# A change to a kernel

A Trainium2 kernel in Tile. Each change is traced through the code before it is run; then its result is given, and at the end why.

## The inputs

From the reference program:

~~~python
D_MODEL = 1024
BATCH = 1
SEQ = 512
DEPTH = 2
N_MEM = 256
NORM_EPS = 1e-6
NEG_INF = -1e30
ATTN_BLOCK = 128
LRU_WIDTH = 1024
LRU_BLOCKS = 16
LRU_BLOCK_DIM = LRU_WIDTH // LRU_BLOCKS
CONV_WIDTH = 4
LRU_C = 8.0
LRU_A_MIN = 0.9
LRU_A_MAX = 0.999
DIL_GROUPS = ((128, 1), (512, 4), (2048, 16))
DIL_HEADS = 4
DIL_HEAD_DIM = 128
DIL_WIDTH = DIL_HEADS * DIL_HEAD_DIM
DIL_QKV = len(DIL_GROUPS) * DIL_WIDTH
MEM_HEADS = 4
MEM_HEAD_DIM = 64
MEM_WIDTH = MEM_HEADS * MEM_HEAD_DIM
NSA_HEADS = 16
NSA_KV_GROUPS = 2
NSA_HEADS_PER_GROUP = NSA_HEADS // NSA_KV_GROUPS
NSA_HEAD_DIM = 64
NSA_WIDTH = NSA_HEADS * NSA_HEAD_DIM
NSA_KV = NSA_KV_GROUPS * NSA_HEAD_DIM
CMP_BLOCK = 32
CMP_STRIDE = 16
SLC_BLOCK = 64
SLC_TOP_N = 8
WIN_SIZE = 512
PHI_HIDDEN = 256
SEL_FORCE = 1e6
N_EVEN = (DEPTH + 1) // 2
N_ODD = DEPTH // 2
HAWK_IN_SPLITS = (LRU_WIDTH, LRU_WIDTH, DIL_QKV, DIL_QKV, DIL_QKV, DIL_WIDTH, MEM_WIDTH, MEM_WIDTH)
HAWK_IN = sum(HAWK_IN_SPLITS)
MEM_LEN = 256
def setup_inputs(seed=0):
    out = dict(first_inputs(seed))
    for name, value in second_inputs(seed + 1).items():
        if name != "x":
            out[name + "_2"] = value
    return out
def setup_inputs(seed=0):
    import zlib
    import numpy as np
    out = dict(_drawn_inputs(seed))
    spreads = {}
    factors = {'hawk_norm': 5.693,
     'hawk_gate_a_b': 8.0,
     'hawk_gate_x_b': 8.0,
     'hawk_mem_norm': 8.0,
     'nsa_norm': 7.273,
     'nsa_pe_k': 8.0,
     'nsa_pe_v': 2.949,
     'nsa_mem_norm': 8.0,
     'mem_2': 3.609,
     'lambda_q1_2': 4.649,
     'lambda_k1_2': 4.924,
     'lambda_q2_2': 8.0,
     'lambda_k2_2': 6.804,
     'diff_subln_g_2': 38.924,
     'w_mem_kv_2': 3.529,
     'w_br_mem_2': 3.528,
     'router_bias_2': 6.895}
    for name, (base, spread) in spreads.items():
        noise = np.random.default_rng([zlib.crc32(name.encode()), seed]).standard_normal(out[name].shape)
        drawn = base * np.exp(spread * noise) if base else spread * noise
        out[name] = __import__('jax').numpy.asarray(drawn.astype(out[name].dtype))
    for name, factor in factors.items():
        out[name] = (out[name] * factor).astype(out[name].dtype)
    return out
~~~

## The kernel

This version passes the check below. Parts that the changes do not touch are left out, as marked.

~~~python
import math
from contextlib import ExitStack, contextmanager
import concourse.bass as bass
import concourse.tile as tile
from concourse import mybir
from concourse.masks import make_identity
F32 = mybir.dt.float32
F32R = mybir.dt.float32r
BF16 = mybir.dt.bfloat16
I32 = mybir.dt.int32
AF = mybir.ActivationFunctionType
OP = mybir.AluOpType
AX = mybir.AxisListType
PSUM = bass.MemoryType.PSUM
DRAM = bass.MemoryType.DRAM
P = 128
T = 512
D = 1024
BIG = 1e30
INV_FREQ = [
    1.0, 0.7498942017555237, 0.5623413324356079, 0.4216965138912201, 0.3162277638912201,
    0.23713737726211548, 0.17782793939113617, 0.1333521455526352, 0.10000000149011612,
# ... lines 23 to 28 left out
ALPHA = 4.0 ** 0.25
N_OV = 7
RAW = 6, 2
ORDER = (0, 2, 1, 2, 0, 2, 2, 1, 2, 0, 2, 1)
SLOTS = (16 + N_OV) * P
T2 = (26, 30, 45, 26)
def slopes(n):
    return [float(2.0 ** (-8.0 * (i + 1) / n)) for i in range(n)]
class K:
    def __init__(self, tc, I, es):
        self.tc, self.nc, self.I = tc, tc.nc, I
        pool = lambda name, bufs=1, **kw: es.enter_context(tc.tile_pool(name=name, bufs=bufs, **kw))
        self.cp = pool("const")
        self.wp = pool("work")
        self.dp = pool("dram", space=DRAM)
        self.n = 0
        self.later = []
    @contextmanager
    def phase(self, name, t2, e=0, r=0, pj=3, ps=2, pt=2, po=1):
        old = getattr(self, "ph", None), getattr(self, "pp", None), getattr(self, "bufs", None)
        self.bufs = {"t2": t2, "e": e, "r": r, "pj": pj, "ps": ps, "pt": pt, "po": po}
        with self.tc.tile_pool(name=name, bufs=1) as self.ph:
            with self.tc.tile_pool(name=name + "p", bufs=1, space=PSUM) as self.pp:
                yield
        self.ph, self.pp, self.bufs = old
    def t2(self, dt=F32, name="t"):
        return self.ph.tile([P, 512], dt, name=name, tag="t2", bufs=self.bufs["t2"])
    def rt(self, name="r", dt=F32):
        return self.ph.tile([P, 512], dt, name=name, tag="r", bufs=self.bufs["r"])
    def et(self, name="e", dt=F32):
        return self.ph.tile([P, 1280], dt, name=name, tag="e", bufs=self.bufs["e"])
    def xt(self):
        t = self.wp.tile([P, 2, 512], F32R, name="x", tag="xt", bufs=8)
        return t[:, 0], t[:, 1]
    def x2(self):
        return [self.t2(F32, "x") for _ in range(2)]
    def small(self, shape, dt=F32, name="s", bufs=3):
        return self.ph.tile([P] + list(shape), dt, name=name, tag=name, bufs=bufs)
    def pj(self, name="pj"):
        return self.pp.tile([P, 512], F32, name=name, tag="pj", bufs=self.bufs["pj"])
    def ps(self, name="ps"):
        return self.pp.tile([P, 512], F32, name=name, tag="ps", bufs=self.bufs["ps"])
    def pt(self, name="pt"):
        return self.pp.tile([P, 512], F32, name=name, tag="pt", bufs=self.bufs["pt"])
    def po(self, name="po"):
        return self.pp.tile([P, 512], F32, name=name, tag="po", bufs=self.bufs["po"])
    def hi(self, out, src, scale=1.0, bias=None):
        if bias is not None or not isinstance(scale, float):
            self.nc.scalar.activation(out, src, AF.Identity, bias=0.0 if bias is None else bias, scale=scale)
        elif scale == 1.0:
            self.nc.scalar.copy(out, src)
        else:
            self.nc.scalar.activation(out, src, AF.Copy, scale=scale)
    def lo(self, out, src, h, scale=1.0):
        if isinstance(scale, float) and scale == 1.0:
            self.nc.vector.tensor_tensor(out, src, h.bitcast(F32), op=OP.subtract)
        else:
            self.nc.vector.scalar_tensor_tensor(out, src, scale, h.bitcast(F32), op0=OP.mult, op1=OP.subtract)
    def split(self, src, scale=1.0, name="y"):
        h, l = self.t2(F32R, name + "h"), self.t2(F32R, name + "l")
        n = src.shape[-1]
        self.hi(h[:, :n], src, scale)
        self.lo(l[:, :n], src, h[:, :n], scale)
        return h, l
    def chunk(self, pieces, kt=4):
        raw = self.wp.tile([P, 4, 256], F32, name="wr", tag="wr", bufs=4)
        wh = self.wp.tile([P, 4, 256], F32R, name="wh", tag="wh", bufs=3)
        wl = self.wp.tile([P, 4, 256], F32R, name="wl", tag="wl", bufs=3)
# ... lines 97 to 102 left out
        ins = self.nc.vector.tensor_tensor(wl[:, :kt, :c], raw[:, :kt, :c], wh[:, :kt, :c].bitcast(F32), op=OP.subtract)
# ... lines 104 to 107 left out
    def wcols(self, W, c0, n=256, k0=0, kt=8):
        out = []
        for k in range(0, kt, 4):
            m = min(4, kt - k)
            r0 = (k0 + k) * P
            ws = W if isinstance(W, list) else [(W, c0, n)]
            h, l = self.chunk([w[r0:r0 + m * P, a:a + b] for w, a, b in ws], m)
            out += [(h[:, i], l[:, i]) for i in range(m)]
        return out
    def mm3(self, ps, a, b, first, last):
        mm = self.nc.tensor.matmul
        mm(ps, a[0], b[0], start=first, stop=False)
        mm(ps, a[0], b[1], start=False, stop=False)
        mm(ps, a[1], b[0], start=False, stop=last)
    def fm(self, w, x, n=512, cols=2):
        for j in range(cols):
            ps = self.pj()
            for k in range(len(w)):
                self.mm3(ps[:, :n], [v[:, j * P:(j + 1) * P] for v in w[k]], [v[:, :n] for v in x[k]],
                         k == 0, k == len(w) - 1)
            yield ps
    def tm(self, w, x, tok, ps):
        n = ps.shape[-1]
        for k in range(len(w)):
            self.mm3(ps, [tok(v) for v in x[k]], [v[:, :n] for v in w[k]], k == 0, k == len(w) - 1)
    def tm2(self, w, x, toks, ps):
        n = ps.shape[-1] // len(toks)
        mm = self.nc.tensor.matmul
        for k in range(len(w)):
            for a, tok in enumerate(toks):
                d = ps[:, a * n:(a + 1) * n]
                end = k == len(w) - 1
                mm(d, tok(x[k][0]), w[k][0][:, :n], start=k == 0 and a == 0, stop=False, skip_group_check=True)
                mm(d, tok(x[k][0]), w[k][1][:, :n], start=False, stop=False, skip_group_check=True)
                mm(d, tok(x[k][1]), w[k][0][:, :n], start=False, stop=end, skip_group_check=True)
    def rsqrt(self, y, v, n):
        nc = self.nc
        t = self.small([16], name="rs")[:, :n]
        nc.vector.tensor_scalar(t.bitcast(I32), v.bitcast(I32), 1, None, op0=OP.logical_shift_right)
        nc.vector.tensor_scalar(y.bitcast(I32), t.bitcast(I32), -1.0, float(0x5F3759DF), op0=OP.mult, op1=OP.add)
        for _ in range(3):
            if n == 1:
                nc.vector.scalar_tensor_tensor(t, y, v, y, op0=OP.mult, op1=OP.mult)
            else:
                nc.vector.tensor_tensor(t, y, y, op=OP.mult)
                nc.vector.tensor_tensor(t, t, v, op=OP.mult)
            nc.vector.tensor_scalar(t, t, -0.5, 1.5, op0=OP.mult, op1=OP.add)
            nc.vector.tensor_tensor(y, y, t, op=OP.mult)
    def rms(self, x, eps=1e-6):
        nc = self.nc
        s = self.small([5], name="rms")
        out = self.x2()
        for h in range(2):
            nc.scalar.activation(out[h], x[h], AF.Square, accum_out=s[:, h:h + 1])
        nc.vector.tensor_tensor(s[:, 2:3], s[:, 0:1], s[:, 1:2], op=OP.add)
        nc.vector.tensor_scalar(s[:, 2:3], s[:, 2:3], 1.0 / D, eps, op0=OP.mult, op1=OP.add)
        self.rsqrt(s[:, 3:4], s[:, 2:3], 1)
        for h in range(2):
            nc.vector.tensor_scalar(out[h], x[h], s[:, 3:4], None, op0=OP.mult)
        return out
    def features(self, xs, i0, out, g=None, b=None):
        nc = self.nc
        c = slice(i0 * P, (i0 + 2) * P)
        for k in range(0, 8, 2):
            ps = self.pt()
            for u in range(2):
                f = (k + u) % 4 * P
                for a in range(2):
                    nc.tensor.transpose(ps[:, (2 * u + a) * P:(2 * u + a + 1) * P], xs[a][k // 4][:, f:f + P], self.ident)
            for u in range(2):
                if len(out) < 8:
                    out.append(self.xt())
                h, l = [v[:, c] for v in out[k + u]]
                src = ps[:, u * 256:(u + 1) * 256]
                gk = 1.0 if g is None else g[:, k + u:k + u + 1]
                if b is not None:
                    t = self.t2(F32, "xb")[:, :256]
                    nc.vector.tensor_scalar(t, src, gk, b[:, k + u:k + u + 1], op0=OP.mult, op1=OP.add)
                    self.hi(h, t)
                    self.lo(l, t, h)
                else:
                    self.hi(h, src, gk)
                    self.lo(l, src, h, gk)
    def load_x(self, src, i):
        x = self.x2()
        for h in range(2):
            self.nc.sync.dma_start(x[h], src[i * P:(i + 1) * P, h * 512:(h + 1) * 512])
        return x
    def constants(self):
        nc, I, cp = self.nc, self.I, self.cp
        self.ident = cp.tile([P, P], F32, name="ident")
# ... lines 199 to 206 left out
        for r in rows:
            src = self.ph.tile([P, P], F32, name=f"vrow{len(self.vec)}")
# ... lines 209 to 216 left out
            dst = cp.tile([P, P], F32, name=f"vec{len(self.vec)}")
# ... lines 218 to 222 left out
    def distances(self, causal):
        nc = self.nc
        t = self.ph.tile([P, 896], F32, name="pd")
        if causal:
            nc.gpsimd.memset(t, 0.0)
        else:
            nc.gpsimd.iota(t, pattern=[[-1, 896]], base=384, channel_multiplier=1, allow_small_or_imprecise_dtypes=True)
        nc.gpsimd.affine_select(t, t, pattern=[[-1, 896]], compare_op=OP.is_ge, fill=BIG if causal else 1e3 * BIG,
                                base=384, channel_multiplier=1)
        return t
    def mk(self, name="mk", dt=F32):
        return self.wp.tile([P, 512], dt, name=name, tag="mk", bufs=6)
    def mem_x(self, name, gain, halves=None, pair=None):
        nc = self.nc
        def own():
            t = self.t2(F32R, "mx")
            return t[:, :256], t[:, 256:]
        pair = pair or own
        xs = []
# ... lines 242 to 287 left out
    def dup(self, ps, hs, ls):
        for a in range(2):
            src = ps[a * 64:(a + 1) * 64]
            for b in range(2):
                self.hi(hs[a][b * 64:(b + 1) * 64], src)
            for b in range(2):
                self.lo(ls[a][b * 64:(b + 1) * 64], src, hs[a][a * 64:(a + 1) * 64])
    def qstack(self, ps, scale, n=512):
        out = []
        for a in range(2):
            q = self.t2(F32R, "q2")
            src = ps[a * 64:(a + 1) * 64, :n]
            hh = q[a * 64:(a + 1) * 64, :n]
            sc = scale[a] if isinstance(scale, list) else scale
            self.hi(hh, src, sc)
            self.lo(q[(1 - a) * 64:(2 - a) * 64, :n], src, hh, sc)
            out.append(q)
        return out
    def scores(self, ps, q, kh, kl, i, n):
        mm = self.nc.tensor.matmul
        c = slice(i * P, (i + 1) * P)
        if isinstance(q, tuple):
            mm(ps, q[0][:, c], kh[:, :n], start=True, stop=False)
            mm(ps, q[1][:, c], kh[:, :n], start=False, stop=False)
            mm(ps, q[0][:, c], kl[:, :n], start=False, stop=True)
        else:
            mm(ps, q[:, c], kh[:, :n], start=True, stop=False)
            mm(ps, q[:, c], kl[:, :n], start=False, stop=True)
    def softmax_neg(self, e, ps, bias, m, l, scale=1.0):
        nc = self.nc
        nc.vector.tensor_tensor_reduce(out=e, in0=ps, in1=bias, scale=scale, scalar=3e38, op0=OP.add, op1=OP.min,
                                       accum_out=m)
        nc.scalar.activation(e, e, AF.Exp, scale=-1.0, bias=m, accum_out=l)
# ... lines 321 to 348 left out
    def silu2(self, ps, n=512):
        nc = self.nc
        t = self.t2(F32, "sz")[:, :n]
        nc.scalar.activation(t, ps, AF.Tanh, scale=0.5)
        nc.vector.scalar_tensor_tensor(t, t, 1.0, ps, op0=OP.add, op1=OP.mult)
        return t
    def out_proj(self, y, W, k0, xs):
        nc = self.nc
        for c in range(0, D, 256):
            w = self.wcols(W, c, k0=k0, kt=len(y))
            for i in range(0, 4, 2):
                ps = self.pj()
                self.tm2(w, y, [lambda v, a=a: v[:, (i + a) * P:(i + a + 1) * P] for a in range(2)], ps)
                for a in range(2):
                    x = xs[i + a][c // 512][:, c % 512:c % 512 + 256]
                    nc.vector.tensor_tensor(x, ps[:, a * 256:(a + 1) * 256], x, op=OP.add)
    def out_pairs(self, y, W, k0, xs, scale, after):
        nc = self.nc
        side = iter(())
# ... lines 368 to 379 left out
    def put(self, dst, i, x):
        for h in range(2):
            self.nc.sync.dma_start(dst[i * P:(i + 1) * P, h * 512:(h + 1) * 512], x[h])
    def hawk(self, x, after, prep):
        nc, I = self.nc, self.I
        W = I["hawk_w_in"][0]
        cp = self.ph
        dx = cp.tile([P, 384], F32, name="dx")
# ... lines 388 to 391 left out
        d1 = cp.tile([P, P], F32, name="d1")
# ... lines 393 to 395 left out
        dm = cp.tile([P, P], I32, name="dm")
        nc.gpsimd.iota(dm, pattern=[[1, P]], base=128, channel_multiplier=-1)
        nc.vector.tensor_scalar(dm, dm, 3, None, op0=OP.bitwise_and)
        d2 = cp.tile([P, P], F32, name="d2")
# ... lines 400 to 412 left out
        xs = [self.load_x(I["x"][0], i) for i in range(4)]
# ... lines 414 to 424 left out
        hb = cp.tile([P, 8], F32, name="hb")
        nc.vector.tensor_scalar(hb, self.vec["hawk_gate_x_b", 0], 0.5, None, op0=OP.mult)
        ya = []
        for c4 in range(0, 8, 2):
            at, xi = [], []
            v4 = [self.rt("v") for _ in range(2)]
            for c in range(c4, c4 + 2):
                if c % 2 == 0:
                    xw = self.fm(self.wcols(W, c * P), x)
                xa = self.ph.tile([P, 544], F32, name="xa", tag="xa", bufs=4)
# ... lines 435 to 476 left out
    def dilated(self, W, x, sp, sl, nscale, dx, d1, d2):
        nc = self.nc
        st = [self.small([4, 2, 2], name=f"st{g}") for g in range(3)]
        es = [[None] * 2 for _ in range(3)]
        for g in range(3):
# ... lines 482 to 500 left out
            for a in range(2):
                slope = sl[g * 4 + sp * 2 + a]
                bt = self.ph.tile([P, 384], F32, name="bt", tag="bt", bufs=2)
# ... lines 504 to 529 left out
        sd = self.dp.tile([T, 3, 4], F32, name=f"sd{sp}")
# ... lines 531 to 598 left out
        for ps in self.fm(self.wcols(W, c0), x):
# ... lines 600 to 610 left out
    def compress_in(self, psk, psv):
        nc, I = self.nc, self.I
        X = []
        for name, ps in (("nsa_pe_k", psk), ("nsa_pe_v", psv)):
# ... lines 615 to 625 left out
    def compress(self, X, out):
        nc, I = self.nc, self.I
        ph = self.pj()
        w1 = {}
        for c in range(4):
            for b, name in enumerate(("nsa_phi_k_w1", "nsa_phi_v_w1")):
                raw = self.wp.tile([P, 4, 256], F32, name="wr", tag="wr", bufs=4)
# ... lines 633 to 641 left out
        pt = self.pt()
        for k in range(2):
            nc.tensor.transpose(pt[:, k * P:(k + 1) * P], h[:, k * P:(k + 1) * P], self.ident)
        hT = self.t2(F32, "hT")
# ... lines 646 to 665 left out
    def nsa(self, x, src, kv, after, prep):
        nc, I, cp = self.nc, self.I, self.ph
        W = I["nsa_w_in"][0]
        pd = self.distances(False)
        cd = cp.tile([P, 4, 32], F32, name="cd")
# ... lines 671 to 673 left out
        X = self.compress_in(*list(self.fm(self.wcols(W, 1024), x)))
        ksh = [self.ph.tile([P, 544], F32R, name="ksh", tag="xa", bufs=4) for _ in range(2)]
        ksl = [self.ph.tile([P, 544], F32R, name="ksl", tag="xa", bufs=4) for _ in range(2)]
# ... lines 677 to 679 left out
        for b, ps in enumerate(self.fm(w, x)):
# ... lines 681 to 690 left out
        G = cp.tile([P, 4, 48], F32, name="G")
        ps = next(self.fm(self.wcols(W, 1792, 128), x, cols=1))
        gl = self.t2(F32, "gl")
        nc.vector.tensor_copy(gl[:48], ps[:48])
        pt = self.pt()
# ... lines 696 to 700 left out
        vis = cp.tile([P, 1], F32, name="vis")
# ... lines 702 to 733 left out
        xs = [self.load_x(src, i) for i in range(4)]
        self.out_pairs(y, I["nsa_w_out"][0], 0, xs, 1.0, lambda i: after(xs, i))
        return mx
    def nsa_proj(self, x, W, c, sl, out):
        qs, sz = [], []
        for j, ps in enumerate(self.fm(self.wcols(W, c * 256), x)):
            qs += self.qstack(ps, [-0.125 / sl[c * 4 + 2 * j + a] for a in range(2)])
            yield
        for ps in self.fm(self.wcols(W, 1840 + c * 256), x):
            sz.append(self.silu2(ps))
            if len(sz) == 2:
                out.append((qs, sz))
            yield
# ... lines 747 to 756 left out
        st = self.small([2, 2, 4], name="nst")
# ... lines 758 to 816 left out
        pt = self.pt()
# ... lines 818 to 826 left out
    def rope_tables(self):
        nc, cp = self.nc, self.cp
        p = self.ph
        pos = p.tile([P, 4], I32, name="pos")
        nc.sync.dma_start(pos, self.I["positions_2"][0].rearrange("(i p) -> p i", p=P))
        posf = p.tile([P, 4], F32, name="posf")
        nc.vector.tensor_copy(posf, pos)
        fr = p.tile([P, 32], F32, name="fr")
        for j, f in enumerate(INV_FREQ):
            nc.gpsimd.memset(fr[:, j:j + 1], f)
        ang = p.tile([P, 4, 32], F32, name="ang")
        for i in range(4):
            nc.vector.tensor_scalar(ang[:, i], fr, posf[:, i:i + 1], None, op0=OP.mult)
        trig = cp.tile([P, 3, 4, 32], F32, name="trig")
        n = p.tile([P, 4, 32], F32, name="n")
# ... lines 842 to 857 left out
        lq = p.tile([P, 4, P], F32, name="lq")
# ... lines 859 to 861 left out
        lp = p.tile([P, 2, 2, 64], F32, name="lp")
# ... lines 863 to 865 left out
        ls = p.tile([P, 2, 2], F32, name="ls")
        nc.vector.tensor_reduce(ls, lp, axis=AX.X, op=OP.add)
        nc.scalar.activation(ls, ls, AF.Exp)
        self.nlam = cp.tile([P, 2], F32, name="nlam")
# ... lines 870 to 893 left out
        def tok(w, ip):
            ps = self.pj()
            self.tm2(w, x, [lambda u, i=i: u[:, i * P:(i + 1) * P] for i in (2 * ip, 2 * ip + 1)], ps)
            return ps
# ... lines 898 to 938 left out
        st = self.small([2, 2, 4], name="dst")
# ... lines 940 to 974 left out
        on = self.t2(F32, "on")
# ... lines 976 to 984 left out
        pt = self.pt()
# ... lines 986 to 1031 left out
    def mem_branch2(self, kv, x, W):
        y = []
        for c in range(2):
            qs = [self.split(ps, float(128 ** -0.5), "q") for ps in self.fm(self.wcols(W, 4608 + c * 256), x)]
            for a in range(2):
                po = self.po()
                self.mem_attn(qs[a], kv, 128, 2 * c + a, po, 0)
                y.append(self.split(po))
        return y
    def gated(self, y, wb, gates, m):
        nc = self.nc
        for c in range(4):
            ts = gates(c)
            for j, ps in enumerate(self.fm(self.wcols(wb, c * 256, kt=len(y)), y)):
                t = ts[j]
                nc.vector.scalar_tensor_tensor(t, t, 1.0, ps, op0=OP.add, op1=OP.mult)
                if len(m) <= 2 * c + j:
                    m.append(t)
                else:
                    nc.vector.tensor_tensor(m[2 * c + j], m[2 * c + j], t, op=OP.add)
    def gates(self, b, c, x, W, ts):
        for ps in self.fm(self.wcols(W, 5120 + b * D + c * 256), x):
            t = self.t2(F32, "gt")
            self.nc.scalar.activation(t, ps, AF.Tanh, scale=0.5)
            ts.append(t)
            yield ts
    def gate_fill(self, x, W, ts):
        for c in range(4):
            yield from self.gates(0, c, x, W, ts)
    def ln_stats(self, r):
        nc = self.nc
        s = self.small([20], name="ln")
        for h in range(2):
            nc.vector.bn_stats(s[:, h * 6:(h + 1) * 6], r[h])
        nc.vector.bn_aggr(s[:, 12:14], s[:, 0:12].rearrange("p (h c) -> p h c", h=2))
        nc.vector.tensor_scalar(s[:, 14:15], s[:, 13:14], 1e-5, None, op0=OP.add)
        self.rsqrt(s[:, 15:16], s[:, 14:15], 1)
        nc.vector.scalar_tensor_tensor(s[:, 16:17], s[:, 12:13], -1.0, s[:, 15:16], op0=OP.mult, op1=OP.mult)
        return s[:, 12:13], s[:, 15:16], s[:, 16:17]
    def normal(self, r, st, vector=0):
        for h in range(2):
            if vector:
                self.nc.vector.tensor_scalar(r[h], r[h], st[0], st[1], op0=OP.subtract, op1=OP.mult)
            else:
                self.nc.scalar.activation(r[h], r[h], AF.Identity, scale=st[1], bias=st[2])
    def affine(self, out, n, gb, mul, add):
        for h in range(2):
            mul.tensor_tensor(out[h], n[h], gb[0][h], op=OP.mult)
            add.tensor_tensor(out[h], out[h], gb[1][h], op=OP.add)
    def bcast(self, ap, l=0):
        ts = []
        for h in range(2):
            t = self.t2(F32, "bc")
            self.nc.sync.dma_start(t, bass.AP(tensor=ap.tensor, offset=ap.offset + l * D + h * 512, ap=[[0, P], [1, 512]]))
            ts.append(t)
        return ts
    def block(self, l, x, src, kv, finish):
        nc, I = self.nc, self.I
        W = I["w_in_2"][l]
# ... lines 1091 to 1122 left out
    def after_mix(self, l, xs, i0, gb, pl, x1):
        nc = self.nc
        vec = lambda name: self.vec[name, 0][:, l * 8:(l + 1) * 8]
        st = [self.ln_stats(xs[i0 + a]) for a in range(2)]
# ... lines 1127 to 1132 left out
        for a in range(2):
            t = self.x2()
            self.affine(t, xs[i0 + a], gb, nc.gpsimd, nc.gpsimd)
            h, lo = [self.wp.tile([P, D], F32R, name="x1", tag="xt", bufs=8) for _ in range(2)]
# ... lines 1137 to 1141 left out
    def moe_constants(self):
        nc, cp = self.nc, self.cp
        self.rev = cp.tile([P, 16], F32, name="rev")
        nc.gpsimd.iota(self.rev, pattern=[[-1, 16]], base=16, channel_multiplier=0, allow_small_or_imprecise_dtypes=True)
        self.e128 = cp.tile([P, 16], F32, name="e128")
        nc.gpsimd.iota(self.e128, pattern=[[P, 16]], base=0, channel_multiplier=0, allow_small_or_imprecise_dtypes=True)
        self.iota = cp.tile([P, P], F32, name="iota")
        nc.gpsimd.iota(self.iota, pattern=[[1, P]], base=1, channel_multiplier=0, allow_small_or_imprecise_dtypes=True)
        self.ov = cp.tile([P, N_OV], F32, name="ov")
        nc.gpsimd.iota(self.ov, pattern=[[1, N_OV]], base=0, channel_multiplier=0, allow_small_or_imprecise_dtypes=True)
        self.ones = cp.tile([P, P], BF16, name="ones")
        nc.gpsimd.memset(self.ones, 1.0)
        self.tri = cp.tile([P, P], BF16, name="tri")
        nc.gpsimd.affine_select(self.tri, self.ones, pattern=[[1, P]], compare_op=OP.is_gt, fill=0.0, base=0,
                                channel_multiplier=-1)
        self.one16 = cp.tile([P, 16], F32, name="one16")
        nc.gpsimd.memset(self.one16, 1.0)
        self.rb = cp.tile([P, 16], F32, name="rb")
        ap = self.I["router_bias_2"]
        nc.sync.dma_start(self.rb, bass.AP(tensor=ap.tensor, offset=ap.offset, ap=[[0, P], [1, 16]]))
        self.wrt = cp.tile([P, 8, 16], F32, name="wrt")
        nc.sync.dma_start(self.wrt, self.I["w_router_2"].rearrange("(k p) e -> p k e", p=P))
        self.yd = self.dp.tile([SLOTS, D], F32, name="yd")
    def clear_slots(self):
        nc = self.nc
        z = self.rt("zero")
        nc.gpsimd.memset(z, 0.0)
        blocks = [self.yd[i * P:(i + 1) * P] for i in range(16, 16 + N_OV)]
        self.later = [lambda d=d: nc.gpsimd.dma_start(d.rearrange("p (h c) -> p h c", h=2),
                                                      z[:, None, :].to_broadcast([P, 2, 512])) for d in blocks]
    def first_max(self, v, oh, t, mx):
        nc = self.nc
        bc = lambda u: u[:, :, None].to_broadcast([P, 4, 16])
        nc.vector.tensor_reduce(mx, v, axis=AX.X, op=OP.max)
        nc.vector.tensor_tensor(t, v, bc(mx), op=OP.is_equal)
        nc.vector.tensor_tensor(t, t, self.rev[:, None, :].to_broadcast([P, 4, 16]), op=OP.mult)
        m2 = self.small([4], name="fm2")
        nc.vector.tensor_reduce(m2, t, axis=AX.X, op=OP.max)
        nc.vector.tensor_tensor(oh, t, bc(m2), op=OP.is_equal)
    def logits(self, n, g, b, pl, i0):
        nc = self.nc
# ... lines 1183 to 1201 left out
    def route(self, pl):
        nc = self.nc
        tt = nc.vector.tensor_tensor
        keep = lambda shape, dt, name: self.wp.tile([P] + shape, dt, name=name, tag=name, bufs=1)
        sc, a, oh1, oh2, sm = [self.small([4, 16], name=f"rt{j}", bufs=1) for j in range(5)]
# ... lines 1207 to 1214 left out
        nc.vector.tensor_reduce(gm, v4(oh1), axis=AX.X, op=OP.max)
# ... lines 1216 to 1220 left out
        tt(sel, oh1, oh2, op=OP.add)
        pp = self.ps()
        nc.tensor.matmul(pp[:, :64], self.tri, sel.rearrange("p i e -> p (i e)"), start=True, stop=False)
        for i in range(3):
            for j in range(i + 1, 4):
                nc.tensor.matmul(pp[:, j * 16:(j + 1) * 16], self.ones, sel[:, i], start=False, stop=i == 2)
        rank = keep([4, 16], F32, "rank")
        p4 = pp[:, :64].rearrange("p (i e) -> p i e", i=4)
        nc.vector.scalar_tensor_tensor(rank, p4, 1.0, sel, op0=OP.add, op1=OP.mult)
        pos = self.small([4, 16], name="rpos", bufs=1)
        nc.vector.tensor_copy(pos, p4)
        pc = self.po()
        for i in range(4):
            nc.tensor.matmul(pc[:, :16], self.ones, sel[:, i], start=i == 0, stop=i == 3)
        cnt = self.small([4, 16], name="rc", bufs=1)
        nc.vector.tensor_copy(cnt[:, 0], pc[:, :16])
        wv = keep([2, 4], F32, "rw")
        tt(a, oh2, sc, op=OP.mult)
        nc.vector.tensor_reduce(wv[:, 1], a, axis=AX.X, op=OP.add)
        nc.vector.tensor_scalar(wv[:, 0], wv[:, 1], 1.0, None, op0=OP.add)
        nc.vector.reciprocal(wv[:, 0], wv[:, 0])
        tt(wv[:, 1], wv[:, 1], wv[:, 0], op=OP.mult)
        nov, inc, bse = cnt[:, 1], cnt[:, 2], cnt[:, 3]
        nc.vector.tensor_scalar(nov, cnt[:, 0], 128.5, None, op0=OP.is_gt)
        for lim in (256.5, 384.5):
            nc.vector.tensor_scalar(inc, cnt[:, 0], lim, None, op0=OP.is_gt)
            tt(nov, nov, inc, op=OP.add)
        nc.vector.tensor_tensor_scan(out=inc, data0=self.one16, data1=nov, initial=0.0, op0=OP.mult, op1=OP.add)
        tt(bse, inc, nov, op=OP.subtract)
        nc.vector.tensor_scalar(bse, bse, 128.0, 15.0 * 128.0, op0=OP.mult, op1=OP.add)
        tt(bse, bse, self.e128, op=OP.subtract)
        nc.vector.tensor_scalar(a, pos, 127.5, None, op0=OP.is_gt)
        tt(a, a, bse[:, None, :].to_broadcast([P, 4, 16]), op=OP.mult)
        tt(pos, pos, a, op=OP.add)
        tt(pos, pos, self.e128[:, None, :].to_broadcast([P, 4, 16]), op=OP.add)
        slot, slotf = keep([4, 2], I32, "rslot"), keep([2, 4], F32, "rslotf")
        for j, oh in enumerate((oh1, oh2)):
            tt(a, oh, pos, op=OP.mult)
            nc.vector.tensor_reduce(slotf[:, j], a, axis=AX.X, op=OP.add)
            nc.vector.tensor_copy(slot[:, :, j], slotf[:, j])
        eb = self.small([N_OV, 16], name="reb", bufs=1)
        tt(eb, inc[:, None, :].to_broadcast([P, N_OV, 16]), self.ov[:, :, None].to_broadcast([P, N_OV, 16]), op=OP.is_le)
        ebf = self.small([8], name="rebf", bufs=1)
        nc.vector.tensor_reduce(ebf[:, :N_OV], eb, axis=AX.X, op=OP.add)
        nc.vector.tensor_scalar(ebf[:, :N_OV], ebf[:, :N_OV], 15.0, None, op0=OP.min)
        nc.vector.tensor_copy(ebf[:, 7:8], inc[:, 15:16])
        ovi = keep([8], I32, "rovi")
        nc.vector.tensor_copy(ovi, ebf)
        return slot, slotf, rank, wv, ovi
    def wrows(self, ap, kt):
        out = []
        for k in range(0, kt, 2):
            self.n += 1
            if self.n % 5 in (0, 2):
                raw = self.wp.tile([P, 2, 512], F32, name="wr", tag="wr", bufs=4)
            else:
                raw = self.ph.tile([P, 2, 512], F32, name="mr", tag="mr", bufs=RAW[0])
            if self.n % 2:
                wh = self.wp.tile([P, 2, 512], F32R, name="wh", tag="wh", bufs=3)
                wl = self.wp.tile([P, 2, 512], F32R, name="wl", tag="wl", bufs=3)
            else:
                wh = self.ph.tile([P, 2, 512], F32R, name="mh", tag="mh", bufs=RAW[1])
                wl = self.ph.tile([P, 2, 512], F32R, name="ml", tag="ml", bufs=RAW[1])
            self.nc.sync.dma_start(raw, ap[k * P:(k + 2) * P].rearrange("(k p) c -> p k c", p=P))
            self.nc.scalar.copy(wh, raw)
            self.nc.vector.tensor_tensor(wl, raw, wh.bitcast(F32), op=OP.subtract)
            out += [(wh[:, i], wl[:, i]) for i in range(2)]
        return out
    def f4(self, dt=F32R, name="f4"):
        return self.ph.tile([P, D], dt, name=name, tag="f4", bufs=6)
    def expert_in(self, xs, oh, n):
        nc = self.nc
        xT = []
        for k in range(0, 8, 2):
            pt = self.pt()
            for u in range(2):
                f = slice((k + u) * P, (k + u + 1) * P)
                for i in range(4):
                    for part in range(2):
                        nc.tensor.matmul(pt[:, u * n:(u + 1) * n], xs[i][part][:, f], oh[:, i], start=i == 0 and part == 0,
                                         stop=i == 3 and part == 1)
            h, lo = self.split(pt[:, :2 * n], 1.0, "xg")
            xT += [(h[:, u * n:(u + 1) * n], lo[:, u * n:(u + 1) * n]) for u in range(2)]
        return xT
    def expert_slots(self, rank, e, eng):
        oh = self.f4(F32R, "oh").rearrange("p (i a s) -> p i a s", i=4, a=2)
        for a in range(2):
            for i in range(4):
                eng.tensor_scalar(oh[:, i, a], self.iota, rank[:, i, e + a:e + a + 1], None, op0=OP.is_equal)
        return oh.rearrange("p i a s -> p i (a s)")
    def expert_up(self, xT, wg, wu):
        nc = self.nc
        pg, pu = self.pj(), self.pj()
        whole = lambda v: v
        self.tm(self.wrows(wg, 8), xT, whole, pg)
        hs = self.t2(F32, "hs")
        nc.scalar.activation(hs, pg, AF.Silu)
        self.tm(self.wrows(wu, 8), xT, whole, pu)
        nc.vector.tensor_tensor(hs, hs, pu, op=OP.mult)
        pt = self.pt()
        for k in range(4):
            self.last_pe = nc.tensor.transpose(pt[:, k * P:(k + 1) * P], hs[:, k * P:(k + 1) * P], self.ident)
        h, lo = self.split(pt, 1.0, "h")
        return [(h[:, k * P:(k + 1) * P], lo[:, k * P:(k + 1) * P]) for k in range(4)]
    def expert_down(self, hT, wd, yrow):
        nc = self.nc
        for c in range(2):
            py = self.pj()
            self.tm(self.wrows(wd[:, c * 512:(c + 1) * 512], 4), hT, lambda v: v, py)
            yo = self.t2(F32, "yo")
            nc.scalar.copy(yo, py)
            nc.scalar.dma_start(yrow[:, c * 512:(c + 1) * 512], yo)
    def moe(self, l, xs, rt):
        nc, I, tc = self.nc, self.I, self.tc
        slot, slotf, rank, wv, ovi = rt
        W = [I[n][l] for n in ("w_exp_gate_2", "w_exp_up_2", "w_exp_down_2")]
        xT = self.expert_in(xs, self.expert_slots(rank, 0, nc.vector), 256)
        hT = None
        for e in range(16):
            if e % 2 == 0:
                nx = self.expert_in(xs, self.expert_slots(rank, e + 2, nc.gpsimd), 256) if e < 14 else None
            o = e % 2 * P
            h2 = self.expert_up([[v[:, o:o + P] for v in t] for t in xT], W[0][e], W[1][e])
            if e:
                self.expert_down(hT, W[2][e - 1], self.yd[(e - 1) * P:e * P])
            hT = h2
            if e % 2:
                xT = nx
        self.expert_down(hT, W[2][15], self.yd[15 * P:16 * P])
        f = []
        for i in range(4):
            with tc.issue_after(self.last_pe.ins):
                f.append(self.x2())
                for h in range(2):
                    o = slice(h * 512, (h + 1) * 512)
                    nc.gpsimd.tensor_tensor(f[i][h], xs[i][0][:, o].bitcast(F32), xs[i][1][:, o].bitcast(F32), op=OP.add)
                    nc.scalar.activation(f[i][h], f[i][h], AF.Copy, scale=ALPHA)
        cur = self.small([P], name="cur", bufs=1)
        nc.vector.tensor_scalar(cur, self.iota, 16.0 * P - 1.0, None, op0=OP.add)
        nov = nc.values_load(ovi[0:1, 7:8], min_val=0, max_val=N_OV)
        with tc.If(nov > 0):
            with tc.For_i(0, nov, 1) as b:
                ev = nc.values_load(ovi[0:1, bass.ds(b, 1)], engines=[mybir.EngineType.SP], min_val=0, max_val=15)
                row = b * P + 16 * P
                we = [w[bass.ds(ev, 1)].rearrange("o k c -> (o k) c") for w in W]
                oh = self.f4(F32R, "oh").rearrange("p (i a s) -> p i a s", i=4, a=2)
                for i in range(4):
                    nc.vector.tensor_scalar(oh[:, i, 1], cur, slotf[:, 0, i:i + 1], None, op0=OP.is_equal)
                    nc.vector.scalar_tensor_tensor(oh[:, i, 0], cur, slotf[:, 1, i:i + 1], oh[:, i, 1].bitcast(F32),
                                                   op0=OP.is_equal, op1=OP.add)
                nc.vector.tensor_scalar(cur, cur, float(P), None, op0=OP.add)
                xT = self.expert_in(xs, oh.rearrange("p i a s -> p i (a s)"), 256)
                xT = [[v[:, :P] for v in t] for t in xT]
                self.expert_down(self.expert_up(xT, we[0], we[1]), we[2], self.yd[bass.ds(row, P)])
        gs = []
        for i in range(4):
            for j in range(2):
                g = self.f4(F32, "yg")
                nc.gpsimd.indirect_dma_start(out=g, out_offset=None, in_=self.yd,
                                             in_offset=bass.IndirectOffsetOnAxis(ap=slot[:, i, j:j + 1], axis=0))
                gs.append(g)
        for i in range(4):
            for j in range(2):
                for h in range(2):
                    nc.vector.scalar_tensor_tensor(f[i][h], gs[2 * i + j][:, h * 512:(h + 1) * 512], wv[:, j, i:i + 1],
                                                   f[i][h], op0=OP.mult, op1=OP.add)
        return f
    def softplus_neg(self):
        nc = self.nc
        lam = self.vec["hawk_lambda", 0]
        s = self.ph.tile([P, 5, 8], F32, name="sp")
        a, z, z2, acc, out = [s[:, i] for i in range(5)]
        nc.scalar.activation(a, lam, AF.Abs)
        nc.scalar.activation(a, a, AF.Exp, scale=-1.0)
        nc.vector.tensor_scalar(z, a, 2.0, None, op0=OP.add)
        nc.vector.reciprocal(z, z)
        nc.vector.tensor_tensor(z, z, a, op=OP.mult)
        nc.vector.tensor_tensor(z2, z, z, op=OP.mult)
        nc.vector.memset(acc, 1.0 / 19.0)
        for d in (17, 15, 13, 11, 9, 7, 5, 3, 1):
            nc.vector.tensor_tensor(acc, acc, z2, op=OP.mult)
            nc.vector.tensor_scalar(acc, acc, 1.0 / d, None, op0=OP.add)
        nc.vector.tensor_tensor(acc, acc, z, op=OP.mult)
        nc.vector.tensor_scalar(out, lam, -1.0, 0.0, op0=OP.mult, op1=OP.max)
        nc.vector.scalar_tensor_tensor(out, acc, 2.0, out, op0=OP.mult, op1=OP.add)
        nc.vector.tensor_scalar(out, out, -8.0, None, op0=OP.mult)
        return out
def body(tc, I, out, stop=None):
    with ExitStack() as es:
        k = K(tc, I, es)
        nc = k.nc
        mid = [k.dp.tile([T, D], F32, name=f"mid{i}") for i in range(3)]
        vec = lambda name: k.vec[name, 0]
        def feed(xs, x, gain, i):
            n = [k.rms(t) for t in xs[i:i + 2]]
            yield n
            k.features(n, i, x, gain)
            yield n
        def after_hawk(x):
            def after(xs, i):
                for a in range(2):
                    k.put(out[0] if stop == "hawk" else mid[0], i + a, xs[i + a])
                return feed(xs, x, vec("nsa_norm"), i)
            return after
        def after_nsa(x):
            def after(xs, i):
                if stop in ("nsa", "nsa1"):
                    for a in range(2):
                        k.put(out[0], i + a, xs[i + a])
                    return
                for n in feed(xs, x, vec("final_norm"), i):
                    yield
                for a in range(2):
                    for h in range(2):
                        nc.gpsimd.tensor_tensor(n[a][h], n[a][h], fg[h], op=OP.mult)
                    k.put(mid[1], i + a, n[a])
            return after
        def between(x):
            def after(f, i, gb, g, b):
                for t in f[i:i + 2]:
                    k.normal(t, k.ln_stats(t))
                k.features(f[i:i + 2], i, x, g, b)
                for a in range(2):
                    k.affine(f[i + a], f[i + a], gb, nc.gpsimd, nc.gpsimd)
                    k.put(out[0] if stop == "ln1" else mid[2], i + a, f[i + a])
            return after
        def final(f, i, gb, g, b):
            for a in range(2):
                t = f[i + a]
                st = k.ln_stats(t)
                if i + a < 3:
                    k.normal(t, st)
                    k.affine(t, t, gb, nc.vector, nc.gpsimd)
                else:
                    for h in range(2):
                        nc.vector.scalar_tensor_tensor(t[h], t[h], st[0], gb[0][h], op0=OP.subtract, op1=OP.mult)
                        nc.vector.scalar_tensor_tensor(t[h], t[h], st[1], gb[1][h], op0=OP.mult, op1=OP.add)
                k.put(out[0], i + a, t)
        src = mid[0]
        x = []
        if stop and stop.endswith("1"):
            src = I["hawk_out"][0]
            with k.phase("pre", t2=40, e=2, r=2):
                k.constants()
                k.moe_constants()
# ... lines 1466 to 1485 left out
                def pair():
                    t = k.rt("mx", F32R)
                    return t[:, :256], t[:, 256:]
# ... lines 1489 to 1501 left out
                def pair():
                    if not held:
                        t = k.et("mx", F32R)
                        held.extend([t[:, 512:1024], t[:, :512]])
                    t = held.pop()
                    return t[:, :256], t[:, 256:]
# ... lines 1508 to 1520 left out
def kernel(**inputs):
# ... lines 1522 to 1525 left out
    arrays, I = {}, {}
    for name, v in inputs.items():
        a = np.ascontiguousarray(v)
        arrays["in_" + name] = a
        I[name] = nc.dram_tensor("in_" + name, a.shape, mybir.dt.from_np(a.dtype), kind="ExternalInput").ap()
    out = nc.dram_tensor("out_0", (1, T, D), F32, kind="ExternalOutput").ap()
# ... lines 1532 to 1536 left out
~~~

## The check

Each version is built for the chip and then run in the instruction-level simulator with its race detector on. The run must end, and the outputs must be finite and agree with the reference within bounds. A version can fail by a data race, a semaphore race, a deadlock, NaN or inf, wrong values, a read of memory that it has not written, or a refusal by the build. The simulator fills memory that was never written with NaN and refuses most reads of bytes that still belong to an earlier tile. Tile gives a tile its slot at its first write; tiles of one tag take their slots in the order in which the code first writes them, while other ready work may be reordered; a deadlock over slots is found when the kernel is built.

## Change 1, to the kernel above

~~~diff
--- before.py
+++ after.py
@@ -1058,13 +1058,13 @@
     def gate_fill(self, x, W, ts):
         for c in range(4):
             yield from self.gates(0, c, x, W, ts)
-    def ln_stats(self, r):
+    def ln_stats(self, r, eps=1e-5):
         nc = self.nc
         s = self.small([20], name="ln")
         for h in range(2):
             nc.vector.bn_stats(s[:, h * 6:(h + 1) * 6], r[h])
         nc.vector.bn_aggr(s[:, 12:14], s[:, 0:12].rearrange("p (h c) -> p h c", h=2))
-        nc.vector.tensor_scalar(s[:, 14:15], s[:, 13:14], 1e-5, None, op0=OP.add)
+        nc.vector.tensor_scalar(s[:, 14:15], s[:, 13:14], eps, None, op0=OP.add)
         self.rsqrt(s[:, 15:16], s[:, 14:15], 1)
         nc.vector.scalar_tensor_tensor(s[:, 16:17], s[:, 12:13], -1.0, s[:, 15:16], op0=OP.mult, op1=OP.mult)
         return s[:, 12:13], s[:, 15:16], s[:, 16:17]
@@ -1166,7 +1166,7 @@
         nc = self.nc
         z = self.rt("zero")
         nc.gpsimd.memset(z, 0.0)
-        blocks = [self.yd[i * P:(i + 1) * P] for i in range(16, 16 + N_OV)]
+        blocks = [self.yd[i * P:(i + 1) * P] for i in range(15, 16 + N_OV)]
         self.later = [lambda d=d: nc.gpsimd.dma_start(d.rearrange("p (h c) -> p h c", h=2),
                                                       z[:, None, :].to_broadcast([P, 2, 512])) for d in blocks]
     def first_max(self, v, oh, t, mx):
@@ -1239,6 +1239,7 @@
         nc.vector.tensor_reduce(wv[:, 1], a, axis=AX.X, op=OP.add)
         nc.vector.tensor_scalar(wv[:, 0], wv[:, 1], 1.0, None, op0=OP.add)
         nc.vector.reciprocal(wv[:, 0], wv[:, 0])
+        nc.vector.tensor_scalar(wv[:, 0], wv[:, 0], 1.0 / ALPHA, None, op0=OP.mult)
         tt(wv[:, 1], wv[:, 1], wv[:, 0], op=OP.mult)
         nov, inc, bse = cnt[:, 1], cnt[:, 2], cnt[:, 3]
         nc.vector.tensor_scalar(nov, cnt[:, 0], 128.5, None, op0=OP.is_gt)
@@ -1258,6 +1259,10 @@
             tt(a, oh, pos, op=OP.mult)
             nc.vector.tensor_reduce(slotf[:, j], a, axis=AX.X, op=OP.add)
             nc.vector.tensor_copy(slot[:, :, j], slotf[:, j])
+        wl, w1 = keep([4], F32, "rwl"), self.small([4], name="rw1", bufs=1)
+        tt(wl, oh1[:, :, 15], wv[:, 0], op=OP.mult)
+        tt(w1, oh2[:, :, 15], wv[:, 1], op=OP.mult)
+        tt(wl, wl, w1, op=OP.add)
         eb = self.small([N_OV, 16], name="reb", bufs=1)
         tt(eb, inc[:, None, :].to_broadcast([P, N_OV, 16]), self.ov[:, :, None].to_broadcast([P, N_OV, 16]), op=OP.is_le)
         ebf = self.small([8], name="rebf", bufs=1)
@@ -1266,7 +1271,7 @@
         nc.vector.tensor_copy(ebf[:, 7:8], inc[:, 15:16])
         ovi = keep([8], I32, "rovi")
         nc.vector.tensor_copy(ovi, ebf)
-        return slot, slotf, rank, wv, ovi
+        return slot, slotf, rank, wv, wl, ovi
     def wrows(self, ap, kt):
         out = []
         for k in range(0, kt, 2):
@@ -1288,7 +1293,7 @@
         return out
     def f4(self, dt=F32R, name="f4"):
         return self.ph.tile([P, D], dt, name=name, tag="f4", bufs=6)
-    def expert_in(self, xs, oh, n):
+    def expert_in(self, xs, oh, n, wide=False):
         nc = self.nc
         xT = []
         for k in range(0, 8, 2):
@@ -1299,7 +1304,13 @@
                     for part in range(2):
                         nc.tensor.matmul(pt[:, u * n:(u + 1) * n], xs[i][part][:, f], oh[:, i], start=i == 0 and part == 0,
                                          stop=i == 3 and part == 1)
-            h, lo = self.split(pt[:, :2 * n], 1.0, "xg")
+            if wide:
+                w = self.f4(F32R, "xg")
+                h, lo = w[:, :512], w[:, 512:]
+                self.hi(h[:, :2 * n], pt[:, :2 * n])
+                self.lo(lo[:, :2 * n], pt[:, :2 * n], h[:, :2 * n])
+            else:
+                h, lo = self.split(pt[:, :2 * n], 1.0, "xg")
             xT += [(h[:, u * n:(u + 1) * n], lo[:, u * n:(u + 1) * n]) for u in range(2)]
         return xT
     def expert_slots(self, rank, e, eng):
@@ -1312,10 +1323,10 @@
         nc = self.nc
         pg, pu = self.pj(), self.pj()
         whole = lambda v: v
-        self.tm(self.wrows(wg, 8), xT, whole, pg)
+        self.tm(wg, xT, whole, pg)
         hs = self.t2(F32, "hs")
         nc.scalar.activation(hs, pg, AF.Silu)
-        self.tm(self.wrows(wu, 8), xT, whole, pu)
+        self.tm(wu, xT, whole, pu)
         nc.vector.tensor_tensor(hs, hs, pu, op=OP.mult)
         pt = self.pt()
         for k in range(4):
@@ -1332,29 +1343,44 @@
             nc.scalar.dma_start(yrow[:, c * 512:(c + 1) * 512], yo)
     def moe(self, l, xs, rt):
         nc, I, tc = self.nc, self.I, self.tc
-        slot, slotf, rank, wv, ovi = rt
+        slot, slotf, rank, wv, wl, ovi = rt
         W = [I[n][l] for n in ("w_exp_gate_2", "w_exp_up_2", "w_exp_down_2")]
-        xT = self.expert_in(xs, self.expert_slots(rank, 0, nc.vector), 256)
+        oh = self.expert_slots(rank, 0, nc.vector)
+        xT = self.expert_in(xs, oh, 256)
         hT = None
-        for e in range(16):
-            if e % 2 == 0:
-                nx = self.expert_in(xs, self.expert_slots(rank, e + 2, nc.gpsimd), 256) if e < 14 else None
+        f = []
+        for e in range(15):
+            if e % 2 == 0 and e < 14:
+                oh = self.expert_slots(rank, e + 2, nc.gpsimd)
+                nx = self.expert_in(xs, oh, 256)
             o = e % 2 * P
-            h2 = self.expert_up([[v[:, o:o + P] for v in t] for t in xT], W[0][e], W[1][e])
+            h2 = self.expert_up([[v[:, o:o + P] for v in t] for t in xT], self.wrows(W[0][e], 8), self.wrows(W[1][e], 8))
+            if e == 13:
+                after = self.last_pe
+            if e == 14:
+                for i in range(4):
+                    with tc.issue_after(after.ins):
+                        f.append(self.x2())
+                        for h in range(2):
+                            o = slice(h * 512, (h + 1) * 512)
+                            nc.gpsimd.tensor_tensor(f[i][h], xs[i][0][:, o].bitcast(F32), xs[i][1][:, o].bitcast(F32), op=OP.add)
             if e:
                 self.expert_down(hT, W[2][e - 1], self.yd[(e - 1) * P:e * P])
             hT = h2
             if e % 2:
                 xT = nx
-        self.expert_down(hT, W[2][15], self.yd[15 * P:16 * P])
-        f = []
+        self.expert_down(hT, W[2][14], self.yd[14 * P:15 * P])
+        wg = self.wrows(W[0][15], 4)
+        pt = self.pt()
         for i in range(4):
-            with tc.issue_after(self.last_pe.ins):
-                f.append(self.x2())
-                for h in range(2):
-                    o = slice(h * 512, (h + 1) * 512)
-                    nc.gpsimd.tensor_tensor(f[i][h], xs[i][0][:, o].bitcast(F32), xs[i][1][:, o].bitcast(F32), op=OP.add)
-                    nc.scalar.activation(f[i][h], f[i][h], AF.Copy, scale=ALPHA)
+            nc.tensor.transpose(pt[:, i * P:(i + 1) * P], oh[:, i, P:].bitcast(F32), self.ident)
+        ct = self.t2(F32R, "ct")
+        nc.scalar.copy(ct, pt)
+        pw = self.pt()
+        for i in range(4):
+            nc.tensor.matmul(pw[:, :1], oh[:, i, P:].bitcast(F32), wl[:, i:i + 1], start=i == 0, stop=i == 3)
+        ws = self.small([1], name="ws", bufs=1)
+        nc.vector.tensor_copy(ws, pw[:, :1])
         cur = self.small([P], name="cur", bufs=1)
         nc.vector.tensor_scalar(cur, self.iota, 16.0 * P - 1.0, None, op0=OP.add)
         nov = nc.values_load(ovi[0:1, 7:8], min_val=0, max_val=N_OV)
@@ -1363,15 +1389,16 @@
                 ev = nc.values_load(ovi[0:1, bass.ds(b, 1)], engines=[mybir.EngineType.SP], min_val=0, max_val=15)
                 row = b * P + 16 * P
                 we = [w[bass.ds(ev, 1)].rearrange("o k c -> (o k) c") for w in W]
-                oh = self.f4(F32R, "oh").rearrange("p (i a s) -> p i a s", i=4, a=2)
+                ob = self.f4(F32R, "oh").rearrange("p (i a s) -> p i a s", i=4, a=2)
                 for i in range(4):
-                    nc.vector.tensor_scalar(oh[:, i, 1], cur, slotf[:, 0, i:i + 1], None, op0=OP.is_equal)
-                    nc.vector.scalar_tensor_tensor(oh[:, i, 0], cur, slotf[:, 1, i:i + 1], oh[:, i, 1].bitcast(F32),
+                    nc.vector.tensor_scalar(ob[:, i, 1], cur, slotf[:, 0, i:i + 1], None, op0=OP.is_equal)
+                    nc.vector.scalar_tensor_tensor(ob[:, i, 0], cur, slotf[:, 1, i:i + 1], ob[:, i, 1].bitcast(F32),
                                                    op0=OP.is_equal, op1=OP.add)
                 nc.vector.tensor_scalar(cur, cur, float(P), None, op0=OP.add)
-                xT = self.expert_in(xs, oh.rearrange("p i a s -> p i (a s)"), 256)
-                xT = [[v[:, :P] for v in t] for t in xT]
-                self.expert_down(self.expert_up(xT, we[0], we[1]), we[2], self.yd[bass.ds(row, P)])
+                xo = self.expert_in(xs, ob.rearrange("p i a s -> p i (a s)"), 256, True)
+                xo = [[v[:, :P] for v in t] for t in xo]
+                self.expert_down(self.expert_up(xo, self.wrows(we[0], 8), self.wrows(we[1], 8)), we[2],
+                                 self.yd[bass.ds(row, P)])
         gs = []
         for i in range(4):
             for j in range(2):
@@ -1379,11 +1406,24 @@
                 nc.gpsimd.indirect_dma_start(out=g, out_offset=None, in_=self.yd,
                                              in_offset=bass.IndirectOffsetOnAxis(ap=slot[:, i, j:j + 1], axis=0))
                 gs.append(g)
+        hT = self.expert_up([[v[:, P:] for v in t] for t in xT], wg + self.wrows(W[0][15][4 * P:], 4), self.wrows(W[1][15], 8))
         for i in range(4):
             for j in range(2):
                 for h in range(2):
                     nc.vector.scalar_tensor_tensor(f[i][h], gs[2 * i + j][:, h * 512:(h + 1) * 512], wv[:, j, i:i + 1],
                                                    f[i][h], op0=OP.mult, op1=OP.add)
+        y = []
+        for c in range(2):
+            py = self.pj()
+            self.tm(self.wrows(W[2][15][:, c * 512:(c + 1) * 512], 4), hT, lambda v: v, py)
+            y.append(self.split(py, ws, "yl"))
+        for p in range(0, 4, 2):
+            for h in range(2):
+                for i in range(p, p + 2):
+                    ps = self.pj()
+                    for part in range(2):
+                        nc.tensor.matmul(ps, ct[:, i * P:(i + 1) * P], y[h][part], start=part == 0, stop=part == 1)
+                    nc.vector.tensor_tensor(f[i][h], f[i][h], ps, op=OP.add)
         return f
     def softplus_neg(self):
         nc = self.nc
@@ -1438,7 +1478,7 @@
         def between(x):
             def after(f, i, gb, g, b):
                 for t in f[i:i + 2]:
-                    k.normal(t, k.ln_stats(t))
+                    k.normal(t, k.ln_stats(t, 1e-5 / ALPHA ** 2))
                 k.features(f[i:i + 2], i, x, g, b)
                 for a in range(2):
                     k.affine(f[i + a], f[i + a], gb, nc.gpsimd, nc.gpsimd)
@@ -1447,7 +1487,7 @@
         def final(f, i, gb, g, b):
             for a in range(2):
                 t = f[i + a]
-                st = k.ln_stats(t)
+                st = k.ln_stats(t, 1e-5 / ALPHA ** 2)
                 if i + a < 3:
                     k.normal(t, st)
                     k.affine(t, t, gb, nc.vector, nc.gpsimd)
~~~

### Trace

1. The hunks, in order.
 - `ln_stats` takes `eps`, default 1e-5, used as an immediate on `s[:, 14:15]`.
 - `clear_slots` lists yd blocks 15..22, 8 instead of 7, all copied from `z`.
 - `route` multiplies `wv[:, 0]` by 1/ALPHA before `wv[:, 1]` is formed from it.
 - `route` adds `wl` (tag `rwl`, work pool, [128,4]) and `w1` (tag `rw1`), and returns six items.
 - `expert_in` gets `wide`, which puts h and lo in one `f4` tile in place of two `t2` tiles.
 - `expert_up` takes lists of weight chunks, so `wrows` runs in the caller.
 - `moe` runs experts 0..14 in the loop and writes `f` at e=14 without ALPHA. Expert 15's first weights, `ct`, `pw` and `ws` come before the If. Its up, down and scatter come after the gathers.
 - The dynamic loop uses `ob`, `xo` and `wide`.
 - `between` and `final` pass `1e-5 / ALPHA ** 2`.

2. Scaling. Before, f was ALPHA·x + m, with m the expert sum. Now f is x + m/ALPHA, because `wv[:, 0]` carries 1/ALPHA and `tt(wv[:, 1], wv[:, 1], wv[:, 0], op=OP.mult)` passes it on. ALPHA is 4^0.25, so ALPHA² = 2. The variance is halved and eps becomes 5e-6, so the normalised result is identical. `final` for token block 3 uses only st[0] and st[1] on the same f, so it scales alike. Both users of f that are printed, `between` and `final`, have the new eps.

3. `wl`. For token t it is oh1[t,15]·wv0 + oh2[t,15]·wv1. `oh1[:, :, 15]` is [128,4], as is `wv[:, 0]`. Every element of `wl` is written by the first `tt`, and `w1` by the second, before the sum. The one-hots are still valid, since the slot loop only reads them. `moe` unpacks six names. The call that carries `rt` is left out, so nothing is concluded from it.

4. yd block 15. Do the gathers meet memory that nobody wrote? Expert 15's tokens with pos below 128 have slot 1920+pos, in block 15. `self.expert_down(hT, W[2][14], self.yd[14 * P:15 * P])` is now the last static write, so block 15 depends on `range(15, 16 + N_OV)`. The eight lambdas bind `d=d`. They are consumed in left-out lines, which are not judged. Given that they run, the gather adds 0·wv, and yd is a tile whose dependencies Tile tracks. Overflow tokens of expert 15 (pos 128 and up) still get slots in blocks 16 and up through `bse`, and the loop still computes those.

5. Which one-hot does expert 15 use? `expert_slots(rank, e + 2, nc.gpsimd)` last runs at e=12, for experts 14 (a=0) and 15 (a=1). At e=14 the condition `e < 14` is false, so `oh` stays. `oh[:, i, P:]` is therefore expert 15, [128 tokens, 128 slots]. `xT = nx` at e=13 takes the pair 14/15. At e=14, o=0 selects expert 14, and afterwards `v[:, P:]` selects expert 15. The reuse of the name `o` for a slice at e=14 comes after the `expert_up` argument was formed, and no later trip reads it. The dynamic loop uses `ob` and `xo`, so neither `oh` nor `xT` is lost.

6. The scatter. `ct` holds oh transposed: [slot, i·128+token]. `pw[:, :1]` sums oh[token,slot]·wl[token] over i, giving a weight per slot; both operands are F32, through the bitcast. `ws` is copied to SBUF. `split(py, ws, "yl")` goes to `AF.Identity` with a [P,1] scale, and `lo` takes `scalar_tensor_tensor`, with one PSUM tensor input. Then `ct[:, i*P:(i+1)*P]` as stationary gives ps[token] = Σ oh·y, both parts accumulated. Tokens with rank above 128 or 0 match no iota value and get 0, so overflow is not counted twice. Empty slots have zero inputs and zero `ws`, hence finite zeros. Transposes write 4×128 columns, one bank; the scatter writes 512 columns, one bank. GpSimd touches no PSUM in the added lines.

7. Weight chunks. Now both `wrows` calls precede `tm` in the code: 8 chunks against 3 `wh` and 2 `mh` slots. Does the third `mh` wait for ever? Its slot is freed by the matmuls on the first `mh`, which come later in the code but need only chunks already written. Ready work may be reordered, so those matmuls run while the copy waits. By hand: c0 wh, c1 mh, c2 wh, c3 mh, c4 wh; c5 needs c1's matmuls, which read only c0/c1-era data and xT. Per-tag order equals consumption order, so no cycle arises.

8. Chunks held over the If. `wg = self.wrows(W[0][15], 4)` makes two chunks, one wh and one mh, last read after the loop. The loop body then has 2 wh and 1 mh. In it each mh chunk is written, read by its matmuls and freed before the next. With one slot the order c1, c3, c5, c7 still advances, since c2's matmuls never need c3. After the If, rows 512..1023 come from `W[0][15][4 * P:]`, again one wh and one mh; `tm` consumes the held pair first. No cycle.

9. `f4`, six slots. Loop: `ob` plus four `xg` is five. `oh` was last read by the `pw` matmuls before the If, and even if counted the sum is six. After it, eight gathers share six slots; the seventh waits for vector reads of gs[0], which need only `f`, `wv` and the gather. Expert 15's instructions between them in the code do not depend on gathers, so this wait ends.

10. `t2`. Counting only the tiles that `moe` makes, here and in the next counts, the old loop peak: xT 8, nx 8, hT 2, new h/lo 2, hs 1 = 21, plus yo. At e=14: xT 8, f 8, hT 2, h2 2, hs 1 = 21, plus yo. In the dynamic loop, of `moe`'s tiles: xT 8, f 8, ct 1, hs 1, h/lo 2 = 20, plus yo. At the end: f 8, ct 1, h/lo 2, yl 4, with xT released after expert 15's matmuls. The wide form is what keeps eight more tiles out of the loop. The new peak does not exceed the old one. Space growth is a few tiny tiles.

11. PSUM. pg, pu and py go through `pj` in order, with each reader (Silu, multiply, copy, split, add) close behind. `pt` and `pw` are read and freed before the If. `f` at e=14 is traced under `issue_after(after.ins)`, whose target is an earlier instruction, so no backward edge exists; its writes read `xs` only.

12. Weighing. No step ended in a failure. The riskiest new access is the pair of weight chunks and xT held across the dynamic loop; it closes because `wide` moves the loop's inputs to `f4` and one `mh` slot still advances. The remaining doubt lies in the unprinted consumer of the extra `later` entry. The forecast is that the run ends with values agreeing with the reference.

Verdict before the run: it passes the check (chance of passing: 80 in 100).

### Result

The version deadlocked.

~~~text
DeadlockException: Deadlock detected!
Tile wh_18955 (needed by I-18841, BassTileConditionalBlock from kernel.py::1387) is waiting for a slot of tag 'wh' (without tag= or offset=, a tile's tag is its name) of pool 'work' (bufs=3); only 1 of that tag's slots is held (by wh_18800), but this control-flow block can't start until as many are free as its body uses.
If the tiles on a line above must be live at the same time, raise bufs= for their tag or give some of them another tag.
  line 1572, in kernel: with tile.TileContext(nc) as tc:
~~~

## Why change 1 failed

Another version passed the same check. Against the failing version:

~~~diff
--- before.py
+++ after.py
@@ -1323,10 +1323,10 @@
         nc = self.nc
         pg, pu = self.pj(), self.pj()
         whole = lambda v: v
-        self.tm(wg, xT, whole, pg)
+        self.tm(wg(), xT, whole, pg)
         hs = self.t2(F32, "hs")
         nc.scalar.activation(hs, pg, AF.Silu)
-        self.tm(wu, xT, whole, pu)
+        self.tm(self.wrows(wu, 8), xT, whole, pu)
         nc.vector.tensor_tensor(hs, hs, pu, op=OP.mult)
         pt = self.pt()
         for k in range(4):
@@ -1354,7 +1354,7 @@
                 oh = self.expert_slots(rank, e + 2, nc.gpsimd)
                 nx = self.expert_in(xs, oh, 256)
             o = e % 2 * P
-            h2 = self.expert_up([[v[:, o:o + P] for v in t] for t in xT], self.wrows(W[0][e], 8), self.wrows(W[1][e], 8))
+            h2 = self.expert_up([[v[:, o:o + P] for v in t] for t in xT], lambda: self.wrows(W[0][e], 8), W[1][e])
             if e == 13:
                 after = self.last_pe
             if e == 14:
@@ -1370,7 +1370,7 @@
             if e % 2:
                 xT = nx
         self.expert_down(hT, W[2][14], self.yd[14 * P:15 * P])
-        wg = self.wrows(W[0][15], 4)
+        wg = []
         pt = self.pt()
         for i in range(4):
             nc.tensor.transpose(pt[:, i * P:(i + 1) * P], oh[:, i, P:].bitcast(F32), self.ident)
@@ -1397,7 +1397,7 @@
                 nc.vector.tensor_scalar(cur, cur, float(P), None, op0=OP.add)
                 xo = self.expert_in(xs, ob.rearrange("p i a s -> p i (a s)"), 256, True)
                 xo = [[v[:, :P] for v in t] for t in xo]
-                self.expert_down(self.expert_up(xo, self.wrows(we[0], 8), self.wrows(we[1], 8)), we[2],
+                self.expert_down(self.expert_up(xo, lambda: self.wrows(we[0], 8), we[1]), we[2],
                                  self.yd[bass.ds(row, P)])
         gs = []
         for i in range(4):
@@ -1406,7 +1406,7 @@
                 nc.gpsimd.indirect_dma_start(out=g, out_offset=None, in_=self.yd,
                                              in_offset=bass.IndirectOffsetOnAxis(ap=slot[:, i, j:j + 1], axis=0))
                 gs.append(g)
-        hT = self.expert_up([[v[:, P:] for v in t] for t in xT], wg + self.wrows(W[0][15][4 * P:], 4), self.wrows(W[1][15], 8))
+        hT = self.expert_up([[v[:, P:] for v in t] for t in xT], lambda: wg + self.wrows(W[0][15], 8), W[1][15])
         for i in range(4):
             for j in range(2):
                 for h in range(2):
~~~

Before the If, `wg = self.wrows(W[0][15], 4)` makes two chunks. `wrows` alternates on `self.n % 2`, so one takes a `wh`/`wl` pair and the other an `mh`/`ml` pair. Their last readers are the matmuls in `hT = self.expert_up(... wg + self.wrows(W[0][15][4 * P:], 4) ...)`, written after the block, so one `wh` slot stays taken across it. Tiles of one tag get their slots in code order, so this tile already holds its slot when the body's wh_18955 asks for one; the message counts only one holder, so it is wh_18800.

The loop body makes 4 gate, 4 up and 4 down chunks. Of these 12, 6 are `wh`, so it cycles through all 3 slots of `bufs=3`.

The deciding rule comes from the message: the block "can't start until as many are free as its body uses". Three are needed and two are free. The third is freed only by matmuls placed after the block, which first write a `pj` tile and so come behind the body's `pj` tiles, while the block waits for it, which closes the cycle. By the same count the `mh` chunk would leave 1 of `RAW[1]` = 2 slots, though the message names only `wh`.

The repair sets `wg = []` and loads all eight row blocks after the gathers with `lambda: wg + self.wrows(W[0][15], 8)`. No weight chunk is then live across the If. That cures the cycle; the early prefetch is given up. The same diff also moves the `wrows` calls back inside `expert_up`, an order that the message does not complain of; the body still makes 6 `wh` tiles. In the kernel before the change, every `wrows` result was consumed on the same side of the If as its creation.

On a chip. The build stops while the instructions are being ordered, so no program exists and nothing reaches a chip.

The trace in hindsight. Step 8 is the false step. It found the held pair and the right counts: "The loop body then has 2 wh and 1 mh". It then assumed that the block could start with what was left and recycle slots one chunk at a time: "With one slot the order c1, c3, c5, c7 still advances". That treats the If as a stretch of ordinary instructions. An If is scheduled as a discrete unit, so its slots must be available at its start. The printed code shows `bufs=3`, 6 `wh` tiles in the body, and a reader of `wg` only below the block.

Step 12 repeated the error by naming this very access as closed by `wide` and the single `mh` slot; `wide` moves only the gathered inputs and frees no weight slot.

Step 10 leaves `yo` unnumbered: the body makes two `yo` tiles, so by this rule its `t2` demand is 5 beside the 21 held (17 made in `moe` and the four `bc` tiles of `gb`), 26 in all. The message does not complain of that tag.

To carry over. When a change hoists a tile above an If or dynamic loop and reads it only below, subtract that held slot from its tag's `bufs` and compare the remainder with the slots the whole block uses, without counting on reuse inside the block.
